# A change to a kernel

A Trainium2 kernel in Tile for eight cores. Each change is traced through the code before it is run; then its result is given, and at the end why.

## The inputs

From the reference program:

~~~python
D_MODEL = 1024
BATCH = 1
SEQ = 128
DEPTH = 1
DEC_BATCH = 1
DEC_SEQ = 1024
PAST_LEN = 128
GRID_W = 64
N_HEADS_A = 8
HEAD_K = 128
HEAD_V = 128
D_A = N_HEADS_A * HEAD_V
N_GROUPS_B = 4
GROUP_B = 128
D_B = N_GROUPS_B * GROUP_B
CHUNK = 32
EPS = 1e-6
SPLITS = (D_A, 2 * D_A, 3 * D_A, 4 * D_A, 5 * D_A, 5 * D_A + D_B, 5 * D_A + 2 * D_B,
          5 * D_A + 2 * D_B + D_MODEL)
D_IN = 5 * D_A + 2 * D_B + 2 * D_MODEL
kernel_name = "hgrn2_fnet_gated_diffusion_step"
_drawn_inputs = setup_float32
def setup_float32(seed: int = 0) -> dict:
    key = jax.random.key(0)
    ks = jax.random.split(key, 16)
    D = D_MODEL
    f32 = jnp.float32
    return {
        "x_prompt": jax.random.normal(ks[0], (BATCH, SEQ, D), f32),
        "x_sample": jax.random.normal(ks[1], (DEC_BATCH, DEC_SEQ, D), f32),
        "state_hgrn": 0.3 * jax.random.normal(ks[2], (DEC_BATCH, DEPTH, 2, N_HEADS_A, HEAD_K, HEAD_V), f32),
        "c": jax.random.normal(ks[3], (DEC_BATCH, D), f32),
        "c_ctx": jax.random.normal(ks[4], (D,), f32),
        "norm_w": 1.0 + 0.01 * jax.random.normal(ks[5], (DEPTH, D), f32),
        "w_ada": 0.5 * D ** -0.5 * jax.random.normal(ks[6], (DEPTH, D, 3 * D), f32),
        "b_ada": 0.02 * jax.random.normal(ks[7], (DEPTH, 3 * D), f32),
        "w_in": D ** -0.5 * jax.random.normal(ks[8], (DEPTH, D, D_IN), f32),
        "lb_raw": 0.5 * jax.random.normal(ks[9], (DEPTH, 2, D_A), f32),
        "gnorm_w": 1.0 + 0.01 * jax.random.normal(ks[10], (DEPTH, D_A), f32),
        "w_pa": D_A ** -0.5 * jax.random.normal(ks[11], (DEPTH, D_A, D), f32),
        "w_pb": D_B ** -0.5 * jax.random.normal(ks[12], (DEPTH, D_B, D), f32),
        "w_o": D ** -0.5 * jax.random.normal(ks[13], (DEPTH, D, D), f32),
        "final_norm_w": 1.0 + 0.01 * jax.random.normal(ks[14], (D,), f32),
    }
def setup_float32(seed=0):
    import zlib
    import numpy as np
    out = dict(_drawn_inputs(seed))
    spreads = {}
    factors = {'state_hgrn': 200.0, 'norm_w': 16.872, 'gnorm_w': 200.0, 'final_norm_w': 179.858}
    for name, (base, spread) in spreads.items():
        noise = np.random.default_rng([zlib.crc32(name.encode()), seed]).standard_normal(out[name].shape)
        drawn = base * np.exp(spread * noise) if base else spread * noise
        out[name] = __import__('jax').numpy.asarray(drawn.astype(out[name].dtype))
    for name, factor in factors.items():
        out[name] = (out[name] * factor).astype(out[name].dtype)
    return out
def setup_inputs():
    return {k: jnp.asarray(v).astype(jnp.bfloat16) for k, v in setup_float32(0).items()}
~~~

## The kernel

This version passes the check below.

~~~python
import numpy as np
import ml_dtypes
import concourse.bass as bass
from concourse import mybir
from concourse.libnrt import PhysicalAddress
from concourse.replica_groups import get_dma_mask_from_physical, logical_to_physical_core_id
BF = mybir.dt.bfloat16
F32 = mybir.dt.float32
U8 = mybir.dt.uint8
AF = mybir.ActivationFunctionType
ALU = mybir.AluOpType
ALL = ("core_a", "core_b", "hbm")
EPS = 1e-6
T = 1152
NCH = 9
GROUPS = [list(range(8))]
def input_shard_spec():
    return {
        "w_ada": (None, None, ALL),
        "b_ada": (None, ALL),
        "state_hgrn": (None, None, None, ALL, None, None),
        "gnorm_w": (None, ALL),
    }
def _tables():
    bf = ml_dtypes.bfloat16
    nf = 256
    freqs = 1.0 / (10000.0 ** (np.arange(nf, dtype=np.float64) / nf))
    def emb(n):
        a = np.arange(n, dtype=np.float64)[:, None] * freqs[None, :]
        return np.concatenate([np.sin(a), np.cos(a)], axis=-1).astype(bf)
    def dft(n, scale):
        j = np.arange(n)
        a = 2 * np.pi * ((j[:, None] * j[None, :]) % n) / n
        return (np.cos(a) * scale), (np.sin(a) * scale)
    cl, sl = dft(1024, 1 / 32.0)
    cp, sp = dft(128, 1 / np.sqrt(128.0))
    cc, sc = dft(128, 1 / np.sqrt(128.0))
    chan = np.concatenate(
        [cc.reshape(128, 2, 64), -sc.reshape(128, 2, 64)], axis=2
    ).transpose(1, 0, 2)
    s = np.arange(32)
    masks = np.zeros((6, 32, 32), np.uint8)
    masks[0] = np.eye(32)
    for i, m in enumerate((1, 2, 4, 8, 16)):
        same = (s[:, None] // (2 * m)) == (s[None, :] // (2 * m))
        diff = (s[:, None] // m) != (s[None, :] // m)
        masks[i + 1] = same & diff
    masks = np.tile(masks.transpose(1, 0, 2), (4, 1, 1))
    chan = np.stack([np.concatenate([chan[e][64 * (1 - e) : 64 * (2 - e)], chan[e][64 * e : 64 * e + 64]]) for e in range(2)])
    fl = np.zeros((1024, 1040))
    fl[:, 0:513] = cl[:, 0:513]
    fl[:, 520:1032] = sl[:, 0:512]
    return {
        "posr": emb(16),
        "posc": np.tile(emb(64), (2, 1)),
        "fl": fl.astype(bf),
        "cp": np.concatenate([cp, sp], axis=1).astype(bf),
        "chan": np.ascontiguousarray(chan).astype(bf),
        "masks": np.ascontiguousarray(masks),
        "perm": np.eye(128)[:, [32 * (p % 4) + p // 4 for p in range(128)]].astype(bf),
        "ident": np.eye(128).astype(bf),
        "identf": np.eye(16).astype(np.float32),
    }
def _arms(tc):
    for arm in tc.SwitchCoreId([mybir.EngineType.Pool], n=128):
        me = arm.logical % 8
        phys = [logical_to_physical_core_id(arm.logical - me + r, arm.node_id_4, trn_type="TRN2") for r in range(8)]
        yield me, [PhysicalAddress.from_phys(p) for p in phys], [get_dma_mask_from_physical(arm.pa.phys, p) for p in phys]
def split_engines(me, legal):
    free = 0xFFFF
    masks = {}
    for r in sorted(range(8), key=lambda r: (bin(legal[r]).count("1"), (r - me) % 8)):
        got = [1 << e for e in range(16) if legal[r] & free & (1 << e)][:2]
        assert len(got) == 2
        masks[r] = sum(got)
        free &= ~masks[r]
    return masks
def exchange(tc, cc, sem, pieces):
    for me, pa, legal in _arms(tc):
        masks = split_engines(me, legal)
        cc.remote_dma_fused(
            [
                bass.RemoteDMATransfer(
                    dma_engine_mask=masks[r],
                    pieces=[
                        ([bass.Src(src)], [bass.Dst(dst, rid=pa[r].rid, pnc=pa[r].pnc, write_sem=sem.sem)])
                        for src, dst in pieces(me, r)
                    ],
                )
                for r in range(8)
            ]
        )
def kernel(tc, ins, outs):
    nc = tc.nc
    pid = nc.partition_id()
    tab = {k: nc.inline_tensor(v, name="tab_" + k) for k, v in _tables().items()}
    y_prompt, y_sample, new_state = outs
    w_in = ins["w_in"]
    xs_d = ins["x_sample"]
    xp_d = ins["x_prompt"]
    from contextlib import ExitStack
    with ExitStack() as es:
        sb = es.enter_context(tc.sbuf_pool(name="sb", bufs=1))
        wk = es.enter_context(tc.sbuf_pool(name="wk", bufs=2))
        px_cm = tc.sbuf_pool(name="px", bufs=1)
        px = px_cm.__enter__()
        ps = es.enter_context(tc.psum_pool(name="ps", bufs=4))
        def bank(shape, dt=F32, tag="s"):
            return ps.tile(shape, dt, tag=tag, name="bank")
        onesm = sb.tile([128, 128], BF, name="onesm")
        nc.vector.memset(onesm[:], 1.0 / 128.0)
        epsc = sb.tile([128, 1], F32, name="epsc")
        nc.vector.memset(epsc[:], EPS)
        nhalf = sb.tile([128, 1], F32, name="nhalf")
        nc.vector.memset(nhalf[:], -0.5)
        posc = sb.tile([128, 512], BF, name="posc")
        nc.sync.dma_start(out=posc[:], in_=tab["posc"][:, :])
        cvec = sb.tile([16, 128], BF, name="cvec")
        nc.scalar.dma_start(out=cvec[0:8, :], in_=ins["c"][0, :].rearrange("(k p) -> k p", p=128))
        nc.scalar.dma_start(out=cvec[8:16, :], in_=ins["c_ctx"][:].rearrange("(k p) -> k p", p=128))
        wada = px.tile([128, 8, 384], BF, name="wada")
        wada_d = ins["w_ada"][0].rearrange("(k p) m -> p k m", p=128)
        nc.scalar.dma_start(out=wada[:, 0:4], in_=wada_d[:, 0:4])
        xt = sb.tile([128, 1024], BF, name="xt")
        rown = px.tile([128, 512], BF, name="rown")
        for h in range(2):
            nc.sync.dma_start(out=xt[h * 64 : h * 64 + 64, :], in_=xs_d[0, bass.ds(pid * 64 + h * 512, 64), :])
        for h in range(2):
            nc.sync.dma_start(
                out=rown[h * 64 : h * 64 + 64, :],
                in_=tab["posr"][bass.ds(pid + h * 8, 1), :].broadcast_to([64, 512]),
            )
        ident = sb.tile([128, 128], BF, name="ident")
        nc.scalar.dma_start(out=ident[:], in_=tab["ident"][:, :])
        nc.scalar.dma_start(out=wada[:, 4:8], in_=wada_d[:, 4:8])
        bada = sb.tile([2, 384], BF, name="bada")
        nc.sync.dma_start(out=bada[:], in_=ins["b_ada"][:, :].broadcast_to([2, 384]))
        xp = px.tile([128, 1024], BF, name="xp")
        nc.sync.dma_start(out=xp[:], in_=xp_d[0])
        wbig = sb.tile([128, 8, 1024], BF, name="wbig")
        def wseg(i, *segs):
            t = wbig[:, i, :].rearrange("p (k c) -> p k c", c=128)
            c0 = 0
            d = None
            for col, n in segs:
                d = nc.sync.dma_start(
                    out=t[:, :, c0 : c0 + n], in_=w_in[0, :, bass.ds(col, n)].rearrange("(k p) c -> p k c", p=128)
                )
                c0 += n
            return t, d
        w_ff, _ = wseg(0, (pid * 128 + 1024, 128))
        identf = sb.tile([16, 16], F32, name="identf")
        nc.sync.dma_start(out=identf[:], in_=tab["identf"][:, :])
        nw_b = sb.tile([128, 8], BF, name="nw_b")
        nc.sync.dma_start(out=nw_b[:], in_=ins["norm_w"][0, :].rearrange("(k p) -> p k", p=128))
        w_fb, _ = wseg(1, (pid * 128 + 2048, 128))
        pw = bank([128, 128], tag="p")
        for _ in range(44):
            nc.tensor.matmul(pw[:], onesm[:], onesm[:], start=True, stop=True)
        warm = sb.tile([128, 1], F32, name="warm")
        nc.scalar.activation(warm[:], epsc[:], AF.Sigmoid)
        pc = bank([128, 16], BF)
        nc.tensor.transpose(pc[:], cvec[:], ident[0:16, 0:16])
        csig = sb.tile([128, 16], F32, name="csig")
        nc.scalar.activation(csig[:], pc[:], AF.Sigmoid)
        csil = sb.tile([128, 8, 2], BF, name="csil")
        nc.vector.tensor_mul(
            csil[:].rearrange("p k v -> p v k"), csig[:].rearrange("p (v k) -> p v k", v=2), pc[:].rearrange("p (v k) -> p v k", v=2)
        )
        pm = bank([2, 384])
        for k in range(8):
            nc.tensor.matmul(pm[:], csil[:, k, :], wada[:, k, :], start=k == 0, stop=k == 7)
        mrow = sb.tile([2, 384], F32, name="mrow")
        nc.vector.tensor_add(mrow[:], pm[:], bada[:])
        def normed(x, name):
            junk = wk.tile([128, 1024], BF, name="junk")
            ss = sb.tile([128, 1], F32, name="ss_" + name)
            nc.scalar.activation(junk[:], x[:], AF.Square, accum_out=ss[:])
            rstd = sb.tile([128, 1], F32, name="rstd_" + name)
            nc.vector.tensor_scalar(rstd[:], ss[:], 1.0 / 1024, EPS, op0=ALU.mult, op1=ALU.add)
            nc.gpsimd.tensor_tensor(rstd[:], rstd[:], nhalf[:, 0:1], op=ALU.pow)
            xn = wk.tile([128, 1024], BF, name="xn")
            nc.vector.tensor_scalar(xn[:], x[:], rstd[:], None, op0=ALU.mult)
            pt = bank([128, 8, 128], BF)
            for k in range(8):
                nc.tensor.transpose(pt[:, k, :], xn[:, k * 128 : k * 128 + 128], ident[:])
            return pt
        nc.vector.tensor_add(xt[:, 512:1024], xt[:, 512:1024], posc[:])
        nc.vector.tensor_add(xt[:, 0:512], xt[:, 0:512], rown[:])
        pt = normed(xt, "s")
        xg = px.tile([128, 8, 128], BF, name="xg")
        nc.vector.tensor_copy(xg[:, 0:4], pt[:, 0:4])
        nc.scalar.copy(xg[:, 4:8], pt[:, 4:8])
        xall = px.tile([128, 8, 8, 128], BF, name="xall")
        mall = sb.tile([16, 384], F32, name="mall")
        with tc.collective(replica_groups=GROUPS, shared_outs=[mall[:], xall[:]], sems=2) as cc:
            i0 = cc.remote_dma_broadcast_einops(mall[:], mrow[:], remote_sem=cc.sems[0], repeat="R p c -> S (R p) c")
            i1 = cc.remote_dma_broadcast_einops(xall[:], xg[:], remote_sem=cc.sems[1], repeat="R p k t -> S p R k t")
            cc.wait_inc(cc.sems[0], i0, acquire=[mall[:]])
            cc.wait_inc(cc.sems[1], i1, acquire=[xall[:]])
        pmt = bank([128, 3, 16])
        for j in range(3):
            nc.tensor.transpose(pmt[:, j, :], mall[:, j * 128 : j * 128 + 128], identf[:])
        modt = sb.tile([128, 2, 24], F32, name="modt")
        for v in range(2):
            nc.vector.tensor_copy(
                modt[:, v, :].rearrange("p (r j) -> p j r", j=3), pmt[:].rearrange("p j (r v) -> p j r v", v=2)[:, :, :, v]
            )
        amul = sb.tile([128, 2, 8], F32, name="amul")
        for v in range(2):
            nc.vector.scalar_tensor_tensor(
                amul[:, v, :], modt[:, v, 8:16], 1.0, nw_b[:], op0=ALU.add, op1=ALU.mult
            )
        ht = sb.tile([128, 8, T], BF, name="ht")
        pp = normed(xp, "p")
        for k in range(8):
            nc.vector.tensor_scalar(
                ht[:, k, 1024:1152], pp[:, k, :], amul[:, 1, k : k + 1], modt[:, 1, k : k + 1], op0=ALU.mult, op1=ALU.add
            )
        for k in range(8):
            src = xall[:, :, k, :].rearrange("p r (h i) -> p h r i", h=2)
            dst = ht[:, k, 0:1024].rearrange("p (h r i) -> p h r i", h=2, r=8)
            sc, sh = amul[:, 0, k : k + 1], modt[:, 0, k : k + 1]
            if k in (2, 5):
                for h in range(2):
                    nc.scalar.activation(dst[:, h], src[:, h], AF.Identity, bias=sh, scale=sc)
            else:
                for h in range(2):
                    nc.vector.tensor_scalar(dst[:, h], src[:, h], sc, sh, op0=ALU.mult, op1=ALU.add)
        nc.vector.tensor_copy(wbig[0:1, 2, 0:1], xall[0:1, 0, 0, 0:1])
        w_q, gate = wseg(2, (pid * 128, 128))
        es.enter_context(tc.issue_after(gate.ins))
        w_uz, _ = wseg(3, (pid * 64 + 5632, 64), (pid * 64 + 5120, 64))
        w_v, _ = wseg(4, (pid * 128 + 3072, 128))
        masks = sb.tile([128, 6, 32], U8, name="masks")
        nc.sync.dma_start(out=masks[:], in_=tab["masks"][:, :, :])
        perm = sb.tile([128, 128], BF, name="perm")
        nc.sync.dma_start(out=perm[:], in_=tab["perm"][:, :])
        w_za, _ = wseg(5, (pid * 128 + 4096, 128))
        w_ga, _ = wseg(6, (pid * 128 + 6144, 128))
        w_gb, _ = wseg(7, (pid * 128 + 7168, 128))
        s0 = sb.tile([128, 2, 128], BF, name="s0")
        nc.sync.dma_start(out=s0[:], in_=ins["state_hgrn"][0, 0, :, 0].rearrange("d c v -> c d v"))
        chan = sb.tile([128, 128], BF, name="chan")
        nc.sync.dma_start(out=chan[:], in_=tab["chan"][bass.ds(pid % 2, 1), :, :].rearrange("a p c -> p (a c)"))
        px_cm.__exit__(None, None, None)
        pf_cm = tc.sbuf_pool(name="pf", bufs=1, reuse_waits="tile")
        pf = pf_cm.__enter__()
        fl = pf.tile([128, 8, 1040], BF, name="fl")
        cp = sb.tile([128, 256], BF, name="cp")
        gn_b = sb.tile([128, 1], BF, name="gn_b")
        nc.sync.dma_start(out=gn_b[:], in_=ins["gnorm_w"][0, :].unsqueeze(1))
        wpb = sb.tile([128, 4, 1024], BF, name="wpb")
        wpa = sb.tile([128, 8, 1024], BF, name="wpa")
        spans = ((0, 512), (512, 512), (1024, 128))
        def proj(w, evac, perm=False, only=None):
            for t0, n in spans if only is None else (spans[only],):
                p = bank([128, 512], tag="p")
                for k in range(8):
                    r = ht[:, k, t0 : t0 + n]
                    o = p[:, 0:n]
                    if perm:
                        r = r.rearrange("p (c j s) -> p c s j", j=4, s=32)
                        o = o.rearrange("p (c s j) -> p c s j", j=4, s=32)
                    nc.tensor.matmul(o, w[:, k, :], r, start=k == 0, stop=k == 7)
                evac(p[:, 0:n], t0, n)
        qs = sb.tile([128, T], BF, name="qs")
        f_f = sb.tile([128, T], F32, name="f_f")
        f_b = sb.tile([128, T], F32, name="f_b")
        g_f = sb.tile([128, T], BF, name="g_f")
        g_b = sb.tile([128, T], BF, name="g_b")
        ks_f = sb.tile([128, T], BF, name="ks_f")
        ks_b = sb.tile([128, T], BF, name="ks_b")
        qp_f = sb.tile([128, T], BF, name="qp_f")
        qp_b = sb.tile([128, T], BF, name="qp_b")
        ksum = sb.tile([128, T], BF, name="ksum")
        za = sb.tile([128, T], BF, name="za")
        zb = sb.tile([64, T], BF, name="zb")
        ut = sb.tile([128, T], BF, name="ut")
        vt = sb.tile([128, 9, 128], BF, name="vt")
        vtp = sb.tile([128, 9, 128], BF, name="vtp")
        ya_a = sb.tile([128, 8, 80], BF, name="ya_a")
        ya_b = sb.tile([128, 8, 64], BF, name="ya_b")
        yb = sb.tile([64, 8, 144], BF, name="yb")
        gates = sb.tile([128, 8, 2, 144], BF, name="gates")
        def by_token_owner(t, t0):
            return {0: t[:, :, 0:64], 512: t[:, :, 80:144], 1024: t[:, :, 64:80]}[t0]
        def as3(ap, t0):
            return ap.rearrange("p (s t) -> p s t", s=8)
        def silu_evac(dst):
            def f(p, t0, n):
                sg = wk.tile([128, 512], BF, name="sg")
                nc.scalar.activation(sg[:, 0:n], p, AF.Sigmoid)
                nc.vector.tensor_mul(dst[:, t0 : t0 + n], sg[:, 0:n], p)
            return f
        def forget_evac(f_, g_, k_):
            def f(p, t0, n):
                nc.scalar.activation(f_[:, t0 : t0 + n], p, AF.Sigmoid)
                nc.scalar.activation(k_[:, t0 : t0 + n], p, AF.Sigmoid, scale=-1.0)
                nc.vector.tensor_copy(g_[:, t0 : t0 + n], f_[:, t0 : t0 + n])
            return f
        def gate_evac(comp):
            def f(p, t0, n):
                nc.scalar.activation(by_token_owner(gates[:, :, comp, :], t0), as3(p, t0), AF.Sigmoid)
            return f
        def uz_evac(p, t0, n):
            nc.scalar.copy(ut[64:128, t0 : t0 + n], p[64:128])
            sg = wk.tile([128, 512], BF, name="sg")
            nc.scalar.activation(sg[0:64, 0:n], p[0:64], AF.Sigmoid)
            nc.vector.tensor_mul(zb[:, t0 : t0 + n], sg[0:64, 0:n], p[0:64])
        proj(w_ff, forget_evac(f_f, g_f, ks_f), True)
        proj(w_fb, forget_evac(f_b, g_b, ks_b), True)
        proj(w_q, silu_evac(qs), True)
        proj(w_uz, uz_evac)
        with tc.collective(replica_groups=GROUPS, shared_outs=[ut[0:64]], sems=1) as cc:
            for me, pa, legal in _arms(tc):
                def to(r, mask, *src_dst):
                    return bass.RemoteDMATransfer(
                        dma_engine_mask=mask,
                        srcs=[bass.Src(a) for a in src_dst[:1]],
                        dsts=[bass.Dst(src_dst[1] if src_dst else None, rid=pa[r].rid, pnc=pa[r].pnc, write_sem=cc.sems[0].sem)],
                    )
                cc.remote_dma_fused([to(me ^ 1, legal[me ^ 1], ut[64:128], ut[0:64])])
                engines = split_engines(me, legal)
                cc.remote_dma_fused([to(r, engines[r]) for r in range(8) if r != me ^ 1])
            cc.wait_inc(cc.sems[0], 30, acquire=[ut[0:64]])
        nc.vector.tensor_copy(fl[0:1, 0, 0:1], ut[0:1, 0:1])
        nc.sync.dma_start(out=fl[:], in_=tab["fl"][:, :].rearrange("(k p) c -> p k c", p=128))
        nc.sync.dma_start(out=cp[:], in_=tab["cp"][:, :])
        nc.sync.dma_start(out=wpa[:], in_=ins["w_pa"][0].rearrange("(k p) c -> p k c", p=128))
        nc.sync.dma_start(out=wpb[:], in_=ins["w_pb"][0].rearrange("(k p) c -> p k c", p=128))
        def proj_v(c0):
            n = min(4, 9 - c0)
            p = bank([128, 4, 128], tag="p")
            for j in range(n):
                for k in range(8):
                    nc.tensor.matmul(
                        p[:, j, :], ht[:, k, (c0 + j) * 128 : (c0 + j) * 128 + 128], w_v[:, k, :], start=k == 0, stop=k == 7
                    )
            nc.scalar.copy(vt[:, c0 : c0 + n, :], p[:, 0:n, :])
            p = bank([128, 4, 128], tag="p")
            nc.tensor.matmul(p[:, 0:n, :], perm[:], vt[:, c0 : c0 + n, :], start=True, stop=True)
            nc.scalar.copy(vtp[:, c0 : c0 + n, :], p[:, 0:n, :])
        nc.vector.tensor_mul(qp_f[:], qs[:], g_f[:])
        nc.vector.tensor_mul(qp_b[:], qs[:], g_b[:])
        nc.vector.tensor_add(ksum[:], ks_f[:], ks_b[:])
        attd = sb.tile([128, 9, 32], BF, name="attd")
        attf = sb.tile([128, 9, 128], BF, name="attf")
        nc.gpsimd.memset(attd[:], 0.0)
        def blk(t, n, j):
            return t[:, n * 128 : n * 128 + 128].rearrange("p (s j) -> p j s", j=4)[:, j, :]
        def half(t, n, j):
            return t[:, n * 128 : n * 128 + 128].rearrange("p (s j) -> p j s", j=4)[:, 2 * j : 2 * j + 2, :]
        def chunk(t, n):
            return t[:, n * 128 : n * 128 + 128].rearrange("p (s j) -> p j s", j=4)
        def diag_level(idx, kk, qq):
            p = bank([128, 9, 32])
            for n in range(NCH):
                for j in range(4):
                    nc.tensor.matmul(p[j * 32 : j * 32 + 32, n, :], blk(kk, n, j), blk(qq, n, j), start=True, stop=True)
            return lambda: nc.vector.copy_predicated(
                attd[:], masks[:, idx, :].unsqueeze(1).broadcast_to([128, 9, 32]), p[:]
            )
        fill = [lambda c0=c0: proj_v(c0) for c0 in (0, 4, 8)]
        for w, ev in ((w_za, silu_evac(za)), (w_ga, gate_evac(0)), (w_gb, gate_evac(1))):
            fill += [lambda i=i, w=w, ev=ev: proj(w, ev, only=i) for i in range(3)]
        late = diag_level(0, ksum, qs)
        tot_f, tot_b = f_f, f_b
        tob_f, tob_b = g_f, g_b
        for li, m in enumerate((1, 2, 4, 8, 16, 32, 64)):
            nb = T // (2 * m)
            if m <= 16:
                nbh = 16 // m
                def lr(t):
                    v = t[:].rearrange("p (b h i j) -> p h b i j", h=2, i=m, j=4)
                    return v[:, 0], v[:, 1]
                def tv(t):
                    v = t[:].rearrange("p (b h j) -> p h b j", h=2, j=4)
                    return v[:, 0], v[:, 1]
                def bc(a):
                    return a.unsqueeze(2).broadcast_to([128, 9 * nbh, m, 4])
            elif m == 32:
                def lr(t):
                    v = t[:].rearrange("p (n s c h) -> p h n s c", h=2, c=2, s=32)
                    return v[:, 0], v[:, 1]
                def tv(t):
                    v = t[:].rearrange("p (n c h) -> p h n c", h=2, c=2)
                    return v[:, 0], v[:, 1]
                def bc(a):
                    return a.unsqueeze(2).broadcast_to([128, 9, 32, 2])
            else:
                def lr(t):
                    v = t[:].rearrange("p (n s h i) -> p h n s i", h=2, i=2, s=32)
                    return v[:, 0], v[:, 1]
                def tv(t):
                    v = t[:].rearrange("p (n h) -> p h n", h=2)
                    return v[:, 0], v[:, 1]
                def bc(a):
                    return a.unsqueeze(2).unsqueeze(3).broadcast_to([128, 9, 32, 2])
            qf_l, qf_r = lr(qp_f)
            qb_l, qb_r = lr(qp_b)
            kf_l, kf_r = lr(ks_f)
            kb_l, kb_r = lr(ks_b)
            if m <= 16:
                qc = wk.tile([128, T], BF, name="qc")
                kc = wk.tile([128, T], BF, name="kc")
                qc_l, qc_r = lr(qc)
                kc_l, kc_r = lr(kc)
                nc.vector.tensor_copy(qc_r, qf_r)
                nc.scalar.copy(qc_l, qb_l)
                nc.vector.tensor_copy(kc_l, kf_l)
                nc.scalar.copy(kc_r, kb_r)
                late, now = diag_level(li + 1, kc, qc), late
            elif m == 32:
                p32 = bank([128, 9, 32])
                for n in range(NCH):
                    for j in range(4):
                        kk, qq = (ks_f, qp_f) if j % 2 == 0 else (ks_b, qp_b)
                        nc.tensor.matmul(p32[j * 32 : j * 32 + 32, n, :], blk(kk, n, j), blk(qq, n, j ^ 1), start=True, stop=True)
                for j in range(4):
                    eng = nc.scalar.copy if j % 2 else nc.vector.tensor_copy
                    eng(attf[j * 32 : j * 32 + 32, :, (j ^ 1) * 32 : (j ^ 1) * 32 + 32], p32[j * 32 : j * 32 + 32])
            else:
                for n0, nn in ((0, 8), (8, 1)):
                    p64 = bank([128, 8, 64])
                    for n in range(n0, n0 + nn):
                        for j in range(4):
                            kk, qq = (ks_f, qp_f) if j < 2 else (ks_b, qp_b)
                            nc.tensor.matmul(
                                p64[j * 32 : j * 32 + 32, n - n0, :], blk(kk, n, j), half(qq, n, 1 - j // 2), start=True, stop=True
                            )
                    for j in range(2):
                        eng = nc.scalar.copy if j % 2 else nc.vector.tensor_copy
                        eng(
                            attf[j * 64 : j * 64 + 64, n0 : n0 + nn, (j ^ 1) * 64 : (j ^ 1) * 64 + 64],
                            p64[j * 64 : j * 64 + 64, 0:nn],
                        )
            tf_l, tf_r = tv(tot_f)
            tb_l, tb_r = tv(tot_b)
            hf_l, hf_r = tv(tob_f)
            hb_l, hb_r = tv(tob_b)
            nc.vector.tensor_mul(qf_r, qf_r, bc(hf_l))
            nc.vector.tensor_mul(qb_l, qb_l, bc(hb_r))
            nc.vector.tensor_mul(kf_l, kf_l, bc(hf_r))
            nc.vector.tensor_mul(kb_r, kb_r, bc(hb_l))
            ntf = sb.tile([128, nb], F32, name=f"totf{m}")
            ntb = sb.tile([128, nb], F32, name=f"totb{m}")
            nsh = lambda t: t[:] if m == 64 else t[:].rearrange("p (b j) -> p b j", j=4 if m <= 16 else 2)
            nc.gpsimd.tensor_mul(nsh(ntf), tf_l, tf_r)
            nc.gpsimd.tensor_mul(nsh(ntb), tb_l, tb_r)
            tot_f, tot_b = ntf, ntb
            if m < 64:
                tob_f = sb.tile([128, nb], BF, name=f"tobf{m}")
                tob_b = sb.tile([128, nb], BF, name=f"tobb{m}")
                nc.scalar.copy(tob_f[:], ntf[:])
                nc.scalar.copy(tob_b[:], ntb[:])
            if m <= 16:
                now()
            elif m == 32:
                late()
            fill.pop(0)()
        for j in range(4):
            nc.scalar.copy(attf[j * 32 : j * 32 + 32, :, j * 32 : j * 32 + 32], attd[j * 32 : j * 32 + 32])
        kt_f = g_f[:].rearrange("p (n c) -> p n c", c=128)
        kt_b = g_b[:].rearrange("p (n c) -> p n c", c=128)
        for kk, kt in ((ks_f, kt_f), (ks_b, kt_b)):
            for c0, nn in ((0, 8), (8, 1)):
                p = bank([128, 8, 128], BF)
                for n in range(nn):
                    nc.tensor.transpose(p[:, n, :], kk[:, (c0 + n) * 128 : (c0 + n) * 128 + 128], ident[:])
                nc.scalar.copy(kt[:, c0 : c0 + nn, :], p[:, 0:nn, :])
        stb = sb.tile([128, 2, 8, 128], BF, name="stb")
        stf = [s0[:, 0, :], s0[:, 1, :]]
        newst = sb.tile([128, 2, 128], BF, name="newst")
        for d, kt in enumerate((kt_f, kt_b)):
            p = bank([128, 128])
            nc.tensor.matmul(p[:], kt[:, 8, :], vtp[:, 8, :], start=True, stop=True)
            nc.scalar.copy(newst[:, d, :], p[:])
        for st in range(7):
            for d, kt in enumerate((kt_f, kt_b)):
                n = st if d == 0 else 7 - st
                nxt = n + 1 if d == 0 else n - 1
                tot = tot_f if d == 0 else tot_b
                p = bank([128, 128])
                nc.tensor.matmul(p[:], kt[:, n, :], vtp[:, n, :], start=True, stop=True)
                cur = wk.tile([128, 128], F32, name=f"st{d}")
                nc.vector.scalar_tensor_tensor(cur[:], stf[d], tot[:, n : n + 1], p[:], op0=ALU.mult, op1=ALU.add)
                nc.scalar.copy(stb[:, d, nxt, :], cur[:])
                stf[d] = cur[:]
        while fill:
            fill.pop(0)()
        rcg = sb.tile([128, 8, 2, 144], BF, name="rcg")
        stall = sb.tile([128, 8, 2, 128], BF, name="stall")
        with tc.collective(replica_groups=GROUPS, shared_outs=[rcg[:], stall[:]], sems=2) as cc:
            inc = cc.remote_dma_broadcast_einops(stall[:], newst[:], remote_sem=cc.sems[1], repeat="R p d v -> S p R d v")
            exchange(tc, cc, cc.sems[0], lambda me, r: [(gates[:, r], rcg[:, me])])
            cc.wait_inc(cc.sems[0], 16, acquire=[rcg[:]])
            cc.wait_inc(cc.sems[1], inc, acquire=[stall[:]])
        wo = wbig
        for k in range(8):
            nc.sync.dma_start(out=wo[:, k, :], in_=ins["w_o"][0, k * 128 : k * 128 + 128, :])
        nc.scalar.preload_act_table_set("natural_log_exp_and_others")
        gn = sb.tile([128, 1], F32, name="gn")
        nc.vector.tensor_copy(gn[:], gn_b[:])
        def head_out(t0, nn, dst):
            p = bank([128, 512])
            for n in range(t0 // 128, (t0 + nn) // 128):
                o = p[:, n * 128 - t0 : n * 128 - t0 + 128]
                nc.tensor.matmul(o, vt[:, n, :], attf[:, n, :], start=True, stop=n == 8)
                if n < 8:
                    sf = s0[:, 0, :] if n == 0 else stb[:, 0, n, :]
                    sbw = s0[:, 1, :] if n == 7 else stb[:, 1, n, :]
                    nc.tensor.matmul(o, sf, chunk(qp_f, n), start=False, stop=False)
                    nc.tensor.matmul(o, sbw, chunk(qp_b, n), start=False, stop=True)
            sq = wk.tile([128, 512], BF, name="sg")
            nc.scalar.activation(sq[:, 0:nn], p[:, 0:nn], AF.Square)
            pq = bank([128, 512])
            nc.tensor.matmul(pq[:, 0:nn], onesm[:], sq[:, 0:nn], start=True, stop=True)
            r1 = wk.tile([128, 512], F32, name="r1")
            nc.scalar.activation(r1[:, 0:nn], pq[:, 0:nn], AF.Ln, bias=epsc[:])
            nc.scalar.activation(r1[:, 0:nn], r1[:, 0:nn], AF.Exp, scale=-0.5)
            o1 = wk.tile([128, 512], BF, name="o1")
            nc.vector.scalar_tensor_tensor(o1[:, 0:nn], p[:, 0:nn], gn[:], r1[:, 0:nn], op0=ALU.mult, op1=ALU.mult)
            nc.vector.tensor_mul(dst, as3(o1[:, 0:nn], t0), as3(za[:, t0 : t0 + nn], t0))
        head_out(0, 512, ya_a[:, :, 0:64])
        head_out(1024, 128, ya_a[:, :, 64:80])
        uc = qs[:].rearrange("p (n c) -> p n c", c=128)
        for c0 in (0, 4, 8):
            n = min(4, 9 - c0)
            p = bank([128, 4, 128], tag="p")
            for j in range(n):
                nc.tensor.matmul(p[:, j, :], ut[:, (c0 + j) * 128 : (c0 + j) * 128 + 128], chan[:], start=True, stop=True)
            nc.scalar.copy(uc[:, c0 : c0 + n, :], p[:, 0:n, :])
        pe_ = bank([64, 512], tag="p")
        for i in range(8):
            nc.tensor.matmul(pe_[:], uc[:, i, 0:64], fl[:, i, 0:512], start=i == 0, stop=i == 7)
        rca_a = sb.tile([128, 8, 80], BF, name="rca_a")
        with tc.collective(replica_groups=GROUPS, shared_outs=[rca_a[:]], sems=1) as cc:
            exchange(tc, cc, cc.sems[0], lambda me, r: [(ya_a[:, r], rca_a[:, me])])
            cc.wait_inc(cc.sems[0], 16, acquire=[rca_a[:]])
        head_out(512, 512, ya_b[:])
        po_ = bank([64, 512], tag="p")
        p5 = bank([64, 129], tag="p")
        for i in range(8):
            st, sp = i == 0, i == 7
            nc.tensor.matmul(po_[:], uc[:, i, 64:128], fl[:, i, 520:1032], start=st, stop=sp)
            nc.tensor.matmul(p5[:, 128:129], uc[:, i, 0:64], fl[:, i, 512:513], start=st, stop=sp)
        nc.tensor.matmul(p5[:, 0:128], uc[:, 8, 0:64], cp[:, 0:128], start=True, stop=False)
        nc.tensor.matmul(p5[:, 0:128], uc[:, 8, 64:128], cp[:, 128:256], start=False, stop=True)
        osb = pf.tile([64, 512], F32, name="osb")
        nc.scalar.copy(osb[:], po_[:])
        yf = ksum[0:64]
        nc.vector.tensor_add(yf[:, 0:512], pe_[:], osb[:])
        nc.vector.tensor_sub(yf[:, 513:1024], pe_[:, 511:0:-1], osb[:, 511:0:-1])
        nc.scalar.copy(yf[:, 512:513], p5[:, 128:129])
        nc.scalar.copy(yf[:, 1024:1152], p5[:, 0:128])
        for t0, n in spans:
            nc.vector.tensor_mul(by_token_owner(yb, t0), as3(zb[:, t0 : t0 + n], t0), as3(yf[:, t0 : t0 + n], t0))
        rca_b = sb.tile([128, 8, 64], BF, name="rca_b")
        rcb = sb.tile([128, 4, 144], BF, name="rcb")
        with tc.collective(replica_groups=GROUPS, shared_outs=[rca_b[:], rcb[:]], sems=1) as cc:
            exchange(
                tc,
                cc,
                cc.sems[0],
                lambda me, r: [
                    (ya_b[:, r], rca_b[:, me]),
                    (yb[:, r], rcb[64 * (me % 2) : 64 * (me % 2) + 64, me // 2]),
                ],
            )
            cc.wait_inc(cc.sems[0], 16, acquire=[rca_b[:], rcb[:]])
        pf_cm.__exit__(None, None, None)
        cpool = es.enter_context(tc.sbuf_pool(name="pc", bufs=1, reuse_waits="tile"))
        xpown = cpool.tile([16, 1024], BF, name="xpown")
        nc.sync.dma_start(out=xpown[:], in_=xp_d[0, bass.ds(pid * 16, 16), :])
        fnw = cpool.tile([128, 1024], BF, name="fnw")
        nc.sync.dma_start(out=fnw[:], in_=ins["final_norm_w"][:].unsqueeze(0).broadcast_to([128, 1024]))
        gtb = cpool.tile([128, 8, 144], F32, name="gtb")
        for v, c0, n in ((0, 0, 64), (1, 64, 16), (0, 80, 64)):
            nc.gpsimd.tensor_copy(gtb[:, :, c0 : c0 + n], modt[:, v, 16:24].unsqueeze(2).broadcast_to([128, 8, n]))
        xot = cpool.tile([128, 8, 144], BF, name="xot")
        p = bank([128, 8, 128], BF)
        for k in range(8):
            nc.tensor.transpose(p[:, k, :], xt[:, k * 128 : k * 128 + 128], ident[:])
        nc.scalar.copy(xot[:, :, 0:64], p[:, :, 0:64])
        nc.scalar.copy(xot[:, :, 80:144], p[:, :, 64:128])
        p = bank([128, 8, 16], BF)
        for k in range(8):
            nc.tensor.transpose(p[:, k, :], xpown[:, k * 128 : k * 128 + 128], ident[0:16, 0:16])
        nc.scalar.copy(xot[:, :, 64:80], p[:])
        mg = cpool.tile([128, 8, 144], BF, name="mg")
        m1 = cpool.tile([128, 8, 144], BF, name="m1")
        m2 = cpool.tile([128, 8, 144], BF, name="m2")
        z = cpool.tile([128, 8, 144], BF, name="z")
        ys_a = cpool.tile([80, 1024], BF, name="ys_a")
        ys_b = cpool.tile([64, 1024], BF, name="ys_b")
        halves = ((0, 80, rca_a, ys_a), (80, 64, rca_b, ys_b))
        def merge_a(c0, n, rca):
            for d0 in (0, 4):
                p = bank([128, 4, n])
                for d in range(4):
                    w0 = (d0 + d) * 128
                    for k in range(8):
                        nc.tensor.matmul(p[:, d, :], wpa[:, k, w0 : w0 + 128], rca[:, k, :], start=k == 0, stop=k == 7)
                sl = (slice(None), slice(d0, d0 + 4), slice(c0, c0 + n))
                nc.vector.tensor_mul(m1[sl], rcg[:, d0 : d0 + 4, 0, c0 : c0 + n], p[:])
        def merge_b(c0, n):
            for d0 in (0, 4):
                p = bank([128, 4, n], tag="p")
                for d in range(4):
                    w0 = (d0 + d) * 128
                    for k in range(4):
                        nc.tensor.matmul(
                            p[:, d, :], wpb[:, k, w0 : w0 + 128], rcb[:, k, c0 : c0 + n], start=k == 0, stop=k == 3
                        )
                sl = (slice(None), slice(d0, d0 + 4), slice(c0, c0 + n))
                nc.vector.tensor_mul(m2[sl], rcg[:, d0 : d0 + 4, 1, c0 : c0 + n], p[:])
                nc.vector.tensor_add(mg[sl], m1[sl], m2[sl])
        def out_proj(c0, n, y):
            for d0 in (0, 4):
                p = bank([128, 4, n])
                for d in range(4):
                    w0 = (d0 + d) * 128
                    for k in range(8):
                        nc.tensor.matmul(p[:, d, :], wo[:, k, w0 : w0 + 128], mg[:, k, c0 : c0 + n], start=k == 0, stop=k == 7)
                sl = (slice(None), slice(d0, d0 + 4), slice(c0, c0 + n))
                nc.vector.tensor_mul(z[sl], p[:], gtb[sl])
                nc.vector.tensor_add(z[sl], z[sl], xot[sl])
            p = bank([128, 1024], BF, tag="p")
            for k in range(8):
                nc.tensor.transpose(p[0:n, k * 128 : k * 128 + 128], z[:, k, c0 : c0 + n], ident[:])
            junk = wk.tile([128, 1024], BF, name="junk")
            s2 = wk.tile([128, 1], F32, name="s2")
            nc.scalar.activation(junk[0:n, :], p[0:n, :], AF.Square, accum_out=s2[0:n, :])
            s3 = wk.tile([128, 1], F32, name="s3")
            nc.vector.tensor_scalar(s3[0:n, :], s2[0:n, :], 1.0 / 1024, EPS, op0=ALU.mult, op1=ALU.add)
            nc.gpsimd.tensor_tensor(s3[0:n, :], s3[0:n, :], nhalf[0:n, 0:1], op=ALU.pow)
            nc.vector.scalar_tensor_tensor(y[:], p[0:n, :], s3[0:n, :], fnw[0:n, :], op0=ALU.mult, op1=ALU.mult)
        merge_a(0, 80, rca_a)
        merge_b(0, 80)
        out_proj(0, 80, ys_a)
        merge_a(80, 64, rca_b)
        merge_b(80, 64)
        out_proj(80, 64, ys_b)
        ysall_a = ht[0:80, :, 0:1024]
        ysall_b = wpa[0:64]
        with tc.collective(replica_groups=GROUPS, shared_outs=[ysall_a, ysall_b], sems=2) as cc:
            i1 = cc.remote_dma_broadcast_einops(ysall_a, ys_a[:], remote_sem=cc.sems[0], repeat="R p f -> S p R f")
            i2 = cc.remote_dma_broadcast_einops(ysall_b, ys_b[:], remote_sem=cc.sems[1], repeat="R p f -> S p R f")
            cc.wait_inc(cc.sems[0], i1, acquire=[ysall_a])
            cc.wait_inc(cc.sems[1], i2, acquire=[ysall_b])
        yo = y_sample[0].rearrange("(h r i) f -> h i r f", h=2, r=8)
        for d in range(2):
            nc.sync.dma_start(out=new_state[0, 0, d].rearrange("h c v -> c h v"), in_=stall[:, :, d, :])
        nc.sync.dma_start(out=yo[0], in_=ysall_a[0:64])
        nc.scalar.dma_start(out=y_prompt[0].rearrange("(r p) f -> p r f", p=16), in_=ysall_a[64:80])
        nc.sync.dma_start(out=yo[1], in_=ysall_b)
~~~

## The check

Each version is built for the chip and then run in the instruction-level simulator with its race detector on. The run must end, and the outputs must be finite and agree with the reference within bounds. A version can fail by a data race, a semaphore race, a deadlock, NaN or inf, wrong values, a read of memory that it has not written, or a refusal by the build. The simulator fills memory that was never written with NaN and refuses most reads of bytes that still belong to an earlier tile. Tile gives a tile its slot at its first write; tiles of one tag take their slots in the order in which the code first writes them, while other ready work may be reordered; a deadlock over slots is found when the kernel is built.

## Change 1, to the kernel above

~~~diff
--- before.py
+++ after.py
@@ -118,9 +118,8 @@
         cvec = sb.tile([16, 128], BF, name="cvec")
         nc.scalar.dma_start(out=cvec[0:8, :], in_=ins["c"][0, :].rearrange("(k p) -> k p", p=128))
         nc.scalar.dma_start(out=cvec[8:16, :], in_=ins["c_ctx"][:].rearrange("(k p) -> k p", p=128))
-        wada = px.tile([128, 8, 384], BF, name="wada")
-        wada_d = ins["w_ada"][0].rearrange("(k p) m -> p k m", p=128)
-        nc.scalar.dma_start(out=wada[:, 0:4], in_=wada_d[:, 0:4])
+        ident = sb.tile([128, 128], BF, name="ident")
+        nc.scalar.dma_start(out=ident[:], in_=tab["ident"][:, :])
         xt = sb.tile([128, 1024], BF, name="xt")
         rown = px.tile([128, 512], BF, name="rown")
         for h in range(2):
@@ -130,8 +129,9 @@
                 out=rown[h * 64 : h * 64 + 64, :],
                 in_=tab["posr"][bass.ds(pid + h * 8, 1), :].broadcast_to([64, 512]),
             )
-        ident = sb.tile([128, 128], BF, name="ident")
-        nc.scalar.dma_start(out=ident[:], in_=tab["ident"][:, :])
+        wada = px.tile([128, 8, 384], BF, name="wada")
+        wada_d = ins["w_ada"][0].rearrange("(k p) m -> p k m", p=128)
+        nc.scalar.dma_start(out=wada[:, 0:4], in_=wada_d[:, 0:4])
         nc.scalar.dma_start(out=wada[:, 4:8], in_=wada_d[:, 4:8])
         bada = sb.tile([2, 384], BF, name="bada")
         nc.sync.dma_start(out=bada[:], in_=ins["b_ada"][:, :].broadcast_to([2, 384]))
@@ -217,16 +217,15 @@
             nc.vector.tensor_scalar(
                 ht[:, k, 1024:1152], pp[:, k, :], amul[:, 1, k : k + 1], modt[:, 1, k : k + 1], op0=ALU.mult, op1=ALU.add
             )
-        for k in range(8):
-            src = xall[:, :, k, :].rearrange("p r (h i) -> p h r i", h=2)
-            dst = ht[:, k, 0:1024].rearrange("p (h r i) -> p h r i", h=2, r=8)
-            sc, sh = amul[:, 0, k : k + 1], modt[:, 0, k : k + 1]
-            if k in (2, 5):
-                for h in range(2):
-                    nc.scalar.activation(dst[:, h], src[:, h], AF.Identity, bias=sh, scale=sc)
-            else:
-                for h in range(2):
-                    nc.vector.tensor_scalar(dst[:, h], src[:, h], sc, sh, op0=ALU.mult, op1=ALU.add)
+        for h in range(2):
+            for k in range(8):
+                src = xall[:, :, k, h * 64 : h * 64 + 64]
+                dst = ht[:, k, h * 512 : h * 512 + 512].rearrange("p (r i) -> p r i", r=8)
+                sc, sh = amul[:, 0, k : k + 1], modt[:, 0, k : k + 1]
+                if k in (2, 5):
+                    nc.scalar.activation(dst, src, AF.Identity, bias=sh, scale=sc)
+                else:
+                    nc.vector.tensor_scalar(dst, src, sc, sh, op0=ALU.mult, op1=ALU.add)
         nc.vector.tensor_copy(wbig[0:1, 2, 0:1], xall[0:1, 0, 0, 0:1])
         w_q, gate = wseg(2, (pid * 128, 128))
         es.enter_context(tc.issue_after(gate.ins))
@@ -327,6 +326,10 @@
         nc.vector.tensor_copy(fl[0:1, 0, 0:1], ut[0:1, 0:1])
         nc.sync.dma_start(out=fl[:], in_=tab["fl"][:, :].rearrange("(k p) c -> p k c", p=128))
         nc.sync.dma_start(out=cp[:], in_=tab["cp"][:, :])
+        xpown = pf.tile([16, 1024], BF, name="xpown")
+        nc.sync.dma_start(out=xpown[:], in_=xp_d[0, bass.ds(pid * 16, 16), :])
+        fnw = pf.tile([128, 1024], BF, name="fnw")
+        nc.sync.dma_start(out=fnw[:], in_=ins["final_norm_w"][:].unsqueeze(0).broadcast_to([128, 1024]))
         nc.sync.dma_start(out=wpa[:], in_=ins["w_pa"][0].rearrange("(k p) c -> p k c", p=128))
         nc.sync.dma_start(out=wpb[:], in_=ins["w_pb"][0].rearrange("(k p) c -> p k c", p=128))
         def proj_v(c0):
@@ -361,9 +364,6 @@
             return lambda: nc.vector.copy_predicated(
                 attd[:], masks[:, idx, :].unsqueeze(1).broadcast_to([128, 9, 32]), p[:]
             )
-        fill = [lambda c0=c0: proj_v(c0) for c0 in (0, 4, 8)]
-        for w, ev in ((w_za, silu_evac(za)), (w_ga, gate_evac(0)), (w_gb, gate_evac(1))):
-            fill += [lambda i=i, w=w, ev=ev: proj(w, ev, only=i) for i in range(3)]
         late = diag_level(0, ksum, qs)
         tot_f, tot_b = f_f, f_b
         tob_f, tob_b = g_f, g_b
@@ -458,7 +458,8 @@
                 now()
             elif m == 32:
                 late()
-            fill.pop(0)()
+        for c0 in (0, 4, 8):
+            proj_v(c0)
         for j in range(4):
             nc.scalar.copy(attf[j * 32 : j * 32 + 32, :, j * 32 : j * 32 + 32], attd[j * 32 : j * 32 + 32])
         kt_f = g_f[:].rearrange("p (n c) -> p n c", c=128)
@@ -487,19 +488,7 @@
                 nc.vector.scalar_tensor_tensor(cur[:], stf[d], tot[:, n : n + 1], p[:], op0=ALU.mult, op1=ALU.add)
                 nc.scalar.copy(stb[:, d, nxt, :], cur[:])
                 stf[d] = cur[:]
-        while fill:
-            fill.pop(0)()
-        rcg = sb.tile([128, 8, 2, 144], BF, name="rcg")
-        stall = sb.tile([128, 8, 2, 128], BF, name="stall")
-        with tc.collective(replica_groups=GROUPS, shared_outs=[rcg[:], stall[:]], sems=2) as cc:
-            inc = cc.remote_dma_broadcast_einops(stall[:], newst[:], remote_sem=cc.sems[1], repeat="R p d v -> S p R d v")
-            exchange(tc, cc, cc.sems[0], lambda me, r: [(gates[:, r], rcg[:, me])])
-            cc.wait_inc(cc.sems[0], 16, acquire=[rcg[:]])
-            cc.wait_inc(cc.sems[1], inc, acquire=[stall[:]])
-        wo = wbig
-        for k in range(8):
-            nc.sync.dma_start(out=wo[:, k, :], in_=ins["w_o"][0, k * 128 : k * 128 + 128, :])
-        nc.scalar.preload_act_table_set("natural_log_exp_and_others")
+        proj(w_za, silu_evac(za))
         gn = sb.tile([128, 1], F32, name="gn")
         nc.vector.tensor_copy(gn[:], gn_b[:])
         def head_out(t0, nn, dst):
@@ -522,8 +511,12 @@
             o1 = wk.tile([128, 512], BF, name="o1")
             nc.vector.scalar_tensor_tensor(o1[:, 0:nn], p[:, 0:nn], gn[:], r1[:, 0:nn], op0=ALU.mult, op1=ALU.mult)
             nc.vector.tensor_mul(dst, as3(o1[:, 0:nn], t0), as3(za[:, t0 : t0 + nn], t0))
+        proj(w_ga, gate_evac(0))
+        proj(w_gb, gate_evac(1))
+        tc.keep_in_program_order(nc.scalar.preload_act_table_set("natural_log_exp_and_others"))
         head_out(0, 512, ya_a[:, :, 0:64])
         head_out(1024, 128, ya_a[:, :, 64:80])
+        head_out(512, 512, ya_b[:])
         uc = qs[:].rearrange("p (n c) -> p n c", c=128)
         for c0 in (0, 4, 8):
             n = min(4, 9 - c0)
@@ -534,11 +527,6 @@
         pe_ = bank([64, 512], tag="p")
         for i in range(8):
             nc.tensor.matmul(pe_[:], uc[:, i, 0:64], fl[:, i, 0:512], start=i == 0, stop=i == 7)
-        rca_a = sb.tile([128, 8, 80], BF, name="rca_a")
-        with tc.collective(replica_groups=GROUPS, shared_outs=[rca_a[:]], sems=1) as cc:
-            exchange(tc, cc, cc.sems[0], lambda me, r: [(ya_a[:, r], rca_a[:, me])])
-            cc.wait_inc(cc.sems[0], 16, acquire=[rca_a[:]])
-        head_out(512, 512, ya_b[:])
         po_ = bank([64, 512], tag="p")
         p5 = bank([64, 129], tag="p")
         for i in range(8):
@@ -556,6 +544,27 @@
         nc.scalar.copy(yf[:, 1024:1152], p5[:, 0:128])
         for t0, n in spans:
             nc.vector.tensor_mul(by_token_owner(yb, t0), as3(zb[:, t0 : t0 + n], t0), as3(yf[:, t0 : t0 + n], t0))
+        xot = pf.tile([128, 8, 144], BF, name="xot")
+        p = bank([128, 8, 128], BF)
+        for k in range(8):
+            nc.tensor.transpose(p[:, k, :], xt[:, k * 128 : k * 128 + 128], ident[:])
+        nc.scalar.copy(xot[:, :, 0:64], p[:, :, 0:64])
+        nc.scalar.copy(xot[:, :, 80:144], p[:, :, 64:128])
+        p = bank([128, 8, 16], BF)
+        for k in range(8):
+            nc.tensor.transpose(p[:, k, :], xpown[:, k * 128 : k * 128 + 128], ident[0:16, 0:16])
+        nc.scalar.copy(xot[:, :, 64:80], p[:])
+        rcg = sb.tile([128, 8, 2, 144], BF, name="rcg")
+        stall = sb.tile([128, 8, 2, 128], BF, name="stall")
+        with tc.collective(replica_groups=GROUPS, shared_outs=[rcg[:], stall[:]], sems=2) as cc:
+            inc = cc.remote_dma_broadcast_einops(stall[:], newst[:], remote_sem=cc.sems[1], repeat="R p d v -> S p R d v")
+            exchange(tc, cc, cc.sems[0], lambda me, r: [(gates[:, r], rcg[:, me])])
+            cc.wait_inc(cc.sems[0], 16, acquire=[rcg[:]])
+            cc.wait_inc(cc.sems[1], inc, acquire=[stall[:]])
+        rca_a = sb.tile([128, 8, 80], BF, name="rca_a")
+        with tc.collective(replica_groups=GROUPS, shared_outs=[rca_a[:]], sems=1) as cc:
+            exchange(tc, cc, cc.sems[0], lambda me, r: [(ya_a[:, r], rca_a[:, me])])
+            cc.wait_inc(cc.sems[0], 16, acquire=[rca_a[:]])
         rca_b = sb.tile([128, 8, 64], BF, name="rca_b")
         rcb = sb.tile([128, 4, 144], BF, name="rcb")
         with tc.collective(replica_groups=GROUPS, shared_outs=[rca_b[:], rcb[:]], sems=1) as cc:
@@ -569,31 +578,18 @@
                 ],
             )
             cc.wait_inc(cc.sems[0], 16, acquire=[rca_b[:], rcb[:]])
-        pf_cm.__exit__(None, None, None)
-        cpool = es.enter_context(tc.sbuf_pool(name="pc", bufs=1, reuse_waits="tile"))
-        xpown = cpool.tile([16, 1024], BF, name="xpown")
-        nc.sync.dma_start(out=xpown[:], in_=xp_d[0, bass.ds(pid * 16, 16), :])
-        fnw = cpool.tile([128, 1024], BF, name="fnw")
-        nc.sync.dma_start(out=fnw[:], in_=ins["final_norm_w"][:].unsqueeze(0).broadcast_to([128, 1024]))
-        gtb = cpool.tile([128, 8, 144], F32, name="gtb")
+        gtb = sb.tile([128, 8, 144], F32, name="gtb")
         for v, c0, n in ((0, 0, 64), (1, 64, 16), (0, 80, 64)):
             nc.gpsimd.tensor_copy(gtb[:, :, c0 : c0 + n], modt[:, v, 16:24].unsqueeze(2).broadcast_to([128, 8, n]))
-        xot = cpool.tile([128, 8, 144], BF, name="xot")
-        p = bank([128, 8, 128], BF)
+        wo = wbig
         for k in range(8):
-            nc.tensor.transpose(p[:, k, :], xt[:, k * 128 : k * 128 + 128], ident[:])
-        nc.scalar.copy(xot[:, :, 0:64], p[:, :, 0:64])
-        nc.scalar.copy(xot[:, :, 80:144], p[:, :, 64:128])
-        p = bank([128, 8, 16], BF)
-        for k in range(8):
-            nc.tensor.transpose(p[:, k, :], xpown[:, k * 128 : k * 128 + 128], ident[0:16, 0:16])
-        nc.scalar.copy(xot[:, :, 64:80], p[:])
-        mg = cpool.tile([128, 8, 144], BF, name="mg")
-        m1 = cpool.tile([128, 8, 144], BF, name="m1")
-        m2 = cpool.tile([128, 8, 144], BF, name="m2")
-        z = cpool.tile([128, 8, 144], BF, name="z")
-        ys_a = cpool.tile([80, 1024], BF, name="ys_a")
-        ys_b = cpool.tile([64, 1024], BF, name="ys_b")
+            nc.sync.dma_start(out=wo[:, k, :], in_=ins["w_o"][0, k * 128 : k * 128 + 128, :])
+        mg = sb.tile([128, 8, 144], BF, name="mg")
+        m1 = sb.tile([128, 8, 144], BF, name="m1")
+        m2 = sb.tile([128, 8, 144], BF, name="m2")
+        z = sb.tile([128, 8, 144], BF, name="z")
+        ys_a = sb.tile([80, 1024], BF, name="ys_a")
+        ys_b = sb.tile([64, 1024], BF, name="ys_b")
         halves = ((0, 80, rca_a, ys_a), (80, 64, rca_b, ys_b))
         def merge_a(c0, n, rca):
             for d0 in (0, 4):
~~~

### Trace

1. Hunks in order.
 - `ident` and its load move above `xt`, and `wada` with its first load moves below `rown`. Sizes are unchanged.
 - The `ht` modulation loop becomes h outer, k inner, with plain slices of `xall` and `ht`.
 - `xpown` and `fnw` move from pool `pc` to `pf` and load after `cp`.
 - The `fill` list goes. `proj_v` runs after the level loop; `proj(w_za)`, `proj(w_ga)` and `proj(w_gb)` run after the state scan.
 - The gates/state collective, the `wo` load and the table preload move later. The preload is wrapped in `tc.keep_in_program_order`.
 - `head_out(512, 512, ya_b[:])` moves ahead of the channel transform.
 - The `rca_a` collective moves after `yb`.
 - `xot` moves to `pf`, before the collectives.
 - `pf_cm.__exit__` and pool `pc` are removed. `gtb`, `mg`, `m1`, `m2`, `z`, `ys_a` and `ys_b` move to `sb`.

2. Does an early read lose its writer by the load moves? `pc` is transposed with `ident[0:16, 0:16]`, and `ident` is loaded before it. `wada` is filled by `[:, 0:4]` and `[:, 4:8]` before the `pm` loop. Both closed.

3. Does the new modulation write the same bytes? For h=0, k=0, the source `xall[:, :, 0, 0:64]` is [128, 8, 64] and the destination `ht[:, 0, 0:512]` viewed as `(r i)` with r=8 is [128, 8, 64]. For h=1, k=7, the destination is columns 512..1023 and the source is tokens 64..127 of each rank. The old rearrangement gave position h*512 + r*64 + i, the same mapping. All 16 pieces are written, and the prompt loop fills 1024..1151.

4. Is anything read before the deferred projections write it? The level loop reads `qp_*`, `ks_*`, `tot*`, `tob*`, `masks` and `perm`-free tiles; none comes from `proj_v`. `vtp` is first read at `vtp[:, 8, :]` in the `newst` loop, after all three `proj_v` calls (c0=0, 4, 8 with n=4, 4, 1). `za` is first read inside `head_out`, after `proj(w_za, ...)`. `gates` is first read by `exchange`, after both gate projections. `silu_evac` is defined earlier, so the name resolves.

5. Do the PSUM slots still turn over? Each tag has four slots, and "s" plus "p" use eight banks. The level loop holds `late` and `now` in "s", or `late` with `p32`, or the `p64` banks: two at most in code order, each evacuated by lines that follow. In the transform, `pe_`, `po_` and `p5` are three "p" tiles, `po_` read at `osb` and the other two at `yf`; no later "p" tile is needed to reach those reads. The two new `xot` banks use "s", after the `head_out` calls have evacuated theirs. No cycle appears.

6. Do the moved collectives keep their waits? `rcg` gets two increments from each of 8 peers, and the wait is 16; `rca_a` and the last exchange also wait for 16. `stall` keeps its wait for `inc`. `merge_a` reads `rcg` and `rca_a` after those acquires, so the moves drop no wait. The `wo` writes into `wbig` still come after all readers, `w_za`, `w_ga` and `w_gb` among them, with tracked tile accesses.

7. Are `xpown` and `fnw` safe in `pf`? They are written by DMA into space that `px` held, and `pf` has `reuse_waits="tile"`, so reuse waits for the earlier tiles' accessors. `xot` is written in columns 0:64, 64:80 and 80:144, all 144, before `out_proj`. Closed on ordering; the space is a separate question.

8. Does SBUF still hold everything? Growth is large, so bytes per partition are added. For `sb` before the change:
 - through `mrow` and the norm scalars: 22732;
 - `mall` 1536, `modt` 192, `amul` 64, `ht` 18432: 42956;
 - `masks`, `perm`, `s0`, `chan`, `cp`, `gn_b`: 44686;
 - `wpb` 8192, `wpa` 16384: 69262;
 - `qs` 2304, `f_f` and `f_b` 9216, six g/ks/qp tiles 13824: 94606;
 - `ksum`, `za`, `zb`, `ut`, `vt`, `vtp` 13824: 108430;
 - `ya_a`, `ya_b`, `yb`, `gates`: 117646;
 - `attd`, `attf`: 120526;
 - `totf`/`totb` 9144 (nb sums to 1143), `tobf`/`tobb` 4536: 134206;
 - `stb`, `newst`, `rcg`, `stall`, `gn`: 147522;
 - `rca_a`, `rca_b`, `rcb`: 150978.

9. `wk` per buffer: `junk` 2048, `xn` 2048, `sg` 1024, `qc` and `kc` 4608, `st0` and `st1` 1024, `r1` 2048, `o1` 1024, two scalars padded to 64: 13888, doubled 27776. `px` is 6144 + 1024 + 2048 + 2048 + 16384 = 27648. Old `pf` is 18688 and old `pc` 24320, each fitting where `px` was. The old total is 150978 + 27776 + 27648 = 206402, under about 208 KiB.

10. After the change, `sb` gains `gtb` 4608, four 2304 tiles 9216, and `ys_a` and `ys_b` 4096: 168898. New `pf` is 16640 + 2048 + 2048 + 2304 + 2048 = 25088. With the region sized by `px`, the total is 168898 + 27776 + 27648 = 224322. Even if only `pf` is counted beside `sb` and `wk`, it is 221762. The Trainium skill's SBUF page gives 224 KiB active and about 208 KiB usable on trn2 once the descriptor scratch is reserved, so the excess is 8770 to 11330 bytes. Without that reserve, 229376 would hold it; no printed line shows the reserve given up.

11. Can the excess be hidden by reuse? `pc` formerly took the bytes of `pf` after `pf_cm.__exit__(None, None, None)`. That line is gone, and `fnw` and `xot` in `pf` are still read in `out_proj`. `sb` is a bufs=1 pool with a different name for each large tile, so dead ones such as `f_f` keep their own tags. Nothing printed returns the space.

12. Is the open pool itself a fault? `pf` was entered by hand and is not on `es`, so `sb` and `wk` unwind under it. The builder's response to that is not printed, so this adds only risk.

13. Weighing: data flow, semaphores and PSUM close. The riskiest access for a pass is the early `fnw` load, closed by the `reuse_waits="tile"` of `pf`. The one finding is the space total, met at build time before any instruction runs and on every schedule. The expected outcome is a refusal for lack of SBUF, with the scratch reserve as the main uncertainty.

Verdict before the run: the build refuses it (chance of passing: 36 in 100).

### Result

The version was refused by the build.

~~~text
ValueError: Not enough space for pool "px" with 27 kb per partition, max_allocated=0 in MemoryType.SB. There was 15.25 kb per partition left
Pool allocated at kernel.py:128
~~~

## Trying a fix

Steps 8 to 11 found this fault. `px` asks 27 kb where 15.25 kb is left, so `sb` must shed 12032 bytes; views of dead `f_f`, `ks_f`, `ks_b`, `qp_f` and `qp_b` shed 13824. The same change left `pf` unclosed, step 12; `es` has to own it.

~~~diff
--- before.py
+++ after.py
@@ -244,6 +244,5 @@
         nc.sync.dma_start(out=chan[:], in_=tab["chan"][bass.ds(pid % 2, 1), :, :].rearrange("a p c -> p (a c)"))
         px_cm.__exit__(None, None, None)
-        pf_cm = tc.sbuf_pool(name="pf", bufs=1, reuse_waits="tile")
-        pf = pf_cm.__enter__()
+        pf = es.enter_context(tc.sbuf_pool(name="pf", bufs=1, reuse_waits="tile"))
         fl = pf.tile([128, 8, 1040], BF, name="fl")
         cp = sb.tile([128, 256], BF, name="cp")
@@ -579,5 +578,5 @@
             )
             cc.wait_inc(cc.sems[0], 16, acquire=[rca_b[:], rcb[:]])
-        gtb = sb.tile([128, 8, 144], F32, name="gtb")
+        gtb = f_f[:].rearrange("p (k t) -> p k t", k=8)
         for v, c0, n in ((0, 0, 64), (1, 64, 16), (0, 80, 64)):
             nc.gpsimd.tensor_copy(gtb[:, :, c0 : c0 + n], modt[:, v, 16:24].unsqueeze(2).broadcast_to([128, 8, n]))
@@ -585,8 +584,8 @@
         for k in range(8):
             nc.sync.dma_start(out=wo[:, k, :], in_=ins["w_o"][0, k * 128 : k * 128 + 128, :])
-        mg = sb.tile([128, 8, 144], BF, name="mg")
-        m1 = sb.tile([128, 8, 144], BF, name="m1")
-        m2 = sb.tile([128, 8, 144], BF, name="m2")
-        z = sb.tile([128, 8, 144], BF, name="z")
+        mg = qp_f[:].rearrange("p (k t) -> p k t", k=8)
+        m1 = ks_f[:].rearrange("p (k t) -> p k t", k=8)
+        m2 = ks_b[:].rearrange("p (k t) -> p k t", k=8)
+        z = qp_b[:].rearrange("p (k t) -> p k t", k=8)
         ys_a = sb.tile([80, 1024], BF, name="ys_a")
         ys_b = sb.tile([64, 1024], BF, name="ys_b")
~~~

The room becomes 15616 + 13824 = 29440 bytes, above the 27648 of `px`; `pf` needs 25088. Each view has 1152 elements of the old tile's dtype. `f_f` is last read at m=1, `ks_f` and `ks_b` by the transposes, `qp_f` and `qp_b` by the last `head_out`, all earlier in program order, so tracked accesses order the new writes. The wrapped table preload and the schedule remain as risks. Chance of passing: 82 in 100.

The patched version passed the check.

The run confirms that the recovered bytes let `px` be placed; the patched version was not run on a chip. The patch cures the fault and keeps what the change set out to do. It gives up only separate storage: each view's writes now wait for the old tile's last use. That "`es` has to own it" is not proven, since no run tested that hunk alone.

## Why change 1 failed

`sb` lasts the whole kernel, and the message shows it already charged when `px` is placed, so a tile in it takes room from `px` however late it is written. The rule comes from the message, the sizes from the code. Before the change the late tiles stood in `pc`, opened after `pf_cm.__exit__(None, None, None)`, in space that `px` and `pf` had given back.

On a chip. The build refuses this version, so no program exists and nothing reaches a chip.

The trace in hindsight. The forecast before the first run was right: the build refused the version for lack of SBUF. Steps 8 to 11 decided it, and the `sb` sum of 150978, the growth of 17920 and `px` at 27648 all recount correctly.

One false step, 10: "the excess is 8770 to 11330 bytes". The message gives 12032, above that range. The low end counted `pf` alone, while `px` is what failed. Step 8 adds small tiles unpadded although step 9 pads its scalars; padding to 32 bytes explains most of the missing 702.

The result settles the scratch reserve that step 13 left open. Step 12 said that the builder's response to the open pool "is not printed". It still is not: the patched version enters `pf` on `es`, and no run left it open with enough space.

To carry over. When tiles move from a late pool that reuses released space into a pool open for the whole kernel, add their bytes to that pool and check at every point that the pools open there fit together, even where one of them closes long before the tiles are written.
